# A change to a kernel

A Trainium2 kernel in raw Bass. Each change is traced through the code before it is run; then its result is given, and at the end why.

## The inputs

From the reference program:

~~~python
D_MODEL = 1024
BATCH = 1
SEQ = 256
DEPTH = 1
N_META = 16
BLOCK = 128
PAD_FRONT = BLOCK - N_META
N_HEADS = 8
QK_NOPE = 64
QK_ROPE = 32
V_DIM = 64
Q_LORA = 256
KV_LORA = 128
ROPE_THETA = 10000.0
ATTN_SCALE = (QK_NOPE + QK_ROPE) ** -0.5
ATTN_WIDTH = N_HEADS * V_DIM
CONV_DIM = 512
CONV_GROUPS = 8
CONV_W = 3
MIX_WIDTH = ATTN_WIDTH + CONV_DIM
IN_COLS = Q_LORA + KV_LORA + QK_ROPE + 3 * CONV_DIM
SPLITS = [Q_LORA, Q_LORA + KV_LORA, Q_LORA + KV_LORA + QK_ROPE,
          Q_LORA + KV_LORA + QK_ROPE + CONV_DIM, Q_LORA + KV_LORA + QK_ROPE + 2 * CONV_DIM]
N_GROUPS = 4
EXPERTS_PER_GROUP = 8
N_EXPERTS = N_GROUPS * EXPERTS_PER_GROUP
TOP_K = 2
D_FF = 256
EPS = 1e-6
NEG_INF = -1e30
POOL_WIDTH = 512
POOL_WINDOWS = (2, 4, 8, 16)
N_POOL_GROUPS = len(POOL_WINDOWS)
POOL_GROUP = POOL_WIDTH // N_POOL_GROUPS
N_Q_HEADS = 8
N_KV_HEADS = 2
HEAD_DIM = 64
Q_GROUP = N_Q_HEADS // N_KV_HEADS
Q_WIDTH = N_Q_HEADS * HEAD_DIM
KV_WIDTH = N_KV_HEADS * HEAD_DIM
def setup_inputs(seed=0):
    out = dict(first_inputs(seed))
    for name, value in second_inputs(seed + 1).items():
        if name != "x":
            out[name + "_2"] = value
    return out
def setup_inputs(seed=0):
    import zlib
    import numpy as np
    out = dict(_drawn_inputs(seed))
    spreads = {}
    factors = {'b_group_router': 4.423,
     'b_expert_router': 2.716,
     'norm_mix_2': 3.51,
     'pool_scale_2': 4.219,
     'sink_2': 64.0,
     'norm_ffn_2': 8.0}
    for name, (base, spread) in spreads.items():
        noise = np.random.default_rng([zlib.crc32(name.encode()), seed]).standard_normal(out[name].shape)
        drawn = base * np.exp(spread * noise) if base else spread * noise
        out[name] = __import__('jax').numpy.asarray(drawn.astype(out[name].dtype))
    for name, factor in factors.items():
        out[name] = (out[name] * factor).astype(out[name].dtype)
    return out
~~~

## The kernel

This version passes the check below. Parts that the changes do not touch are left out, as marked.

~~~python
from contextlib import ExitStack
import concourse.bass as bass
from concourse import mybir
F32 = mybir.dt.float32
F32R = mybir.dt.float32r
I32 = mybir.dt.int32
ALU = mybir.AluOpType
ACT = mybir.ActivationFunctionType
AX = mybir.AxisListType
P = 128
D = 1024
DT = D // P
TOK = 256
NT = TOK // P
# ... lines 15 to 26 left out
GROUPS, PER_GROUP, EXPERTS, FF = 4, 8, 32, 256
CAP = 32
PAIRS = PER_GROUP // 4
# ... lines 30 to 39 left out
SLOT = 2048
WORK = 17408
B1 = 17
Q_SLOT = 4
SPLIT1 = 12
MOE_GROUP = PAIRS * Q_SLOTS
B2 = 21
FFN_SLOTS = 3 * F2T // 2
SH_GATE, SH_UP, SH_DOWN = B1 - 3, B1 - 2, B1 - 1
MOE_AT = B1 - 3
SHARED_GROUP = 1
SH_GATE_AT = MOE_AT
UP_BEHIND, TURNED_BEHIND, DOWN_BEHIND = 2, 1, 7
# ... lines 53 to 59 stand in the diff
AGAIN_AT = ASIDE_END + SLOTS
AGAIN_END = AGAIN_AT + AGAIN
ASIDE_FROM = WORK - ASIDE_WORK * SLOT
STREAM = B1 + GROUPS * MOE_GROUP + B2 + FFN_SLOTS
C_ID = 0
C_FREQ = C_ID + P
C_POS = C_FREQ + ROPE // 2
# ... lines 67 to 77 left out
V_GMIX = 0
V_GQ = V_GMIX + DT
# ... lines 80 to 82 left out
V_GCONV = V_GATT + CT
V_GFFN = V_GCONV + CT
V_GMIX2 = V_GFFN + DT
V_GFFN2 = V_GMIX2 + DT
V_PSC = V_GFFN2 + DT
# ... lines 88 to 98 left out
def two_blocks(nc, x, meta, consts, small, gains, positions, stream, out):
    ctx = ExitStack()
    with ctx:
# ... lines 102 to 105 left out
        ring = sb("ring", [P, SLOTS, SLOT])
# ... lines 107 to 110 left out
        extra = sb("extra", [P, EXTRA, SLOT])
        extra_r = nc.alloc_sbuf_tensor_at("extra_r", [P, EXTRA, SLOT], F32R, offset=nc.sbuf_base - 4 * EXTRA * SLOT)
# ... lines 113 to 126 left out
        xh = halved(single[:, rows_at:], NT, D)
        xl = halved(single[:, rows_at + NT * D:], NT, D)
        sel = halved(single[:, rows_at + 2 * NT * D:], NT, PER_GROUP * CAP)
        selT = halved(single[:, rows_at + 2 * NT * D + NT * PER_GROUP * CAP:], PAIRS, TOK)
        assert rows_at + 2 * NT * D + NT * PER_GROUP * CAP + PAIRS * TOK == 3 * SLOT
# ... lines 132 to 139 left out
        def cut(*shape, dt=F32):
            n = 1
            for s in shape:
                n *= s
            a = (work if dt is F32 else work_r)[:, top[0]:top[0] + n]
            top[0] += n
            assert top[0] <= WORK, top
            if len(shape) == 2:
                return a.rearrange("p (a b) -> p a b", b=shape[1])
            return a
        ps = ctx.enter_context(nc.psum_tensor("ps", [P, 8, 512], F32))
# ... lines 151 to 199 left out
        sg_s, hs_tok, hs = (late[:, i * NT * FF:(i + 1) * NT * FF].rearrange("p (a b) -> p a b", b=w)
                            for i, w in enumerate((FF, FF, TOK)))
        sg = cut(FF)
        htok = cut(FF)
        hid = turned_w[:, 2 * SLOT:2 * SLOT + FF].rearrange("p (a b) -> p a b", b=P)
        logit = cut(NT, GROUPS + EXPERTS)
        rankp = cut(NT, EXPERTS)
# ... lines 207 to 212 stand in the diff
        xn2 = cut(NT, D)
        squares_at = top[0]
        at_hi, at_lo = cut(CT, TOK, dt=F32R), cut(CT, TOK, dt=F32R)
        squares = work[:, squares_at:squares_at + NT * D].rearrange("p (a b) -> p a b", b=D)
        yp_hi, yp_lo = cut(4, TOK, dt=F32R), cut(4, TOK, dt=F32R)
        q2T = cut(CT, TOK)
# ... lines 219 to 243 left out
        ssb, msb, rsb = scol(2), scol(2), scol(2)
# ... lines 245 to 256 left out
        const_in, const2_in, gain_in = sem("const_in"), sem("const2_in"), sem("gain_in")
        full = [sem(f"slot_full{i}") for i in range(SLOTS)]
        full2 = [sem(f"slot2_full{i}") for i in range(SLOTS)]
        used, split_used = sem("slots_used"), sem("split_used")
        names = """init ss_done rs_done xn_done turn_ps turn_act turn_dve z_ps z_sb rz_done zn_done kr_done
            conv_ps gc_sb conv_done convg_done mrg_high t3_ps c_sb kr_sb q_ps q_sb kn_ps kn_sb v_ps v_sb qr_done
            qt_ps qt_act qt_dve s_ps pad_done cu_done nm_done e_done p_done pt_ps pt_sb o_ps sq_done ssm_ps msm_done
            rsm_done mix_ps mix_done h1_done xh_done xl_done hst_ps hst_sb lg_ps route_a route_b
            chosen_done rank_ps rounds_done sgu_ps ssg_done hs_done cms_done gmix_done gmoe_done dve_step pool_step sin_in tab_done
            sel_done rank_step st_ps st_sb xg_ps xg_act xg_dve gu_ps sg_done ht_done ht_ps hid_done y_ps yh_done yl_done
# ... lines 267 to 270 left out
        def is_aside(n):
            return ASIDE_AT <= n < ASIDE_END or AGAIN_AT <= n < AGAIN_END
        def aside_number(n):
            return n - ASIDE_AT - 1 if n < ASIDE_END else n - AGAIN_AT
        def ring_number(n):
            return n if n < ASIDE_AT else n - ASIDE if n < AGAIN_AT else n - ASIDE - AGAIN
        def ring_entry(r):
            return r if r < ASIDE_AT else r + ASIDE if r + ASIDE < AGAIN_AT else r + ASIDE + AGAIN
        def home(n):
            if not is_aside(n):
                return ring[:, ring_number(n) % SLOTS, :]
            i = aside_number(n)
            if i < 0:
# ... lines 284 to 291 stand in the diff
            return work[:, at:at + SLOT]
        def slot_ready(eng, n):
            if n == ASIDE_AT:
# ... lines 295 to 302 stand in the diff
                eng.wait_ge(full[ring_number(n) % SLOTS], 16 * (ring_number(n) // SLOTS + 1))
        def count2(n):
            return 16 * (n // SLOTS + 2 + (1 if n % SLOTS < AGAIN else 0))
        def split_slot(k):
            if k < SPLIT1:
                n = k if k < Q_SLOT else k + 2
# ... lines 309 to 316 left out
        def split_high_half(act, k, half):
# ... lines 318 to 323 left out
            act.activation(w_hi[k % HIGHS][:, a], ring[:, place, a], ACT.Copy).then_inc(s["whi_done"], 1)
        def split_low_half(dve, k, half):
# ... lines 326 to 328 left out
            dve.tensor_tensor(ring_r[:, place, a], ring[:, place, a], w_hi[k % HIGHS][:, a].bitcast(F32), ALU.subtract
# ... lines 330 to 335 left out
        def entry_at(n):
            if n < MOE_AT or n > SH_DOWN_AT:
# ... lines 338 to 354 left out
        def attention_out(act, hp):
            act.wait_ge(s["o_ps"], 4 * (hp + 1))
            act.activation(mrg_hi[:, hp, :], ps[:, 6 + hp % 2, 0:TOK], ACT.Copy, scale=vec[:, V_GATT + hp:V_GATT + hp + 1])
            act.activation(sq[:, hp, :], ps[:, 6 + hp % 2, 0:TOK], ACT.Square).then_inc(s["sq_done"], 1)
        def attention_low(dve, hp):
            dve.wait_ge(s["sq_done"], CT + hp + 1)
            dve.scalar_tensor_tensor(mrg_lo[:, hp, :], ps[:, 6 + hp % 2, 0:TOK], vec[:, V_GATT + hp:V_GATT + hp + 1],
                                     mrg_hi[:, hp, :].bitcast(F32), ALU.mult, ALU.subtract).then_inc(s["att_low"], 1)
        def attention2_out(act, hp):
            act.wait_ge(s["o2_ps"], 4 * (hp + 1))
            act.activation(at_hi[:, hp, :], ps[:, 6 + hp % 2, 0:TOK], ACT.Copy).then_inc(s["o2_sb"], 1)
        def attention2_low(dve, hp):
            dve.wait_ge(s["o2_sb"], hp + 1)
            dve.tensor_tensor(at_lo[:, hp, :], ps[:, 6 + hp % 2, 0:TOK], at_hi[:, hp, :].bitcast(F32), ALU.subtract
# ... lines 369 to 371 left out
        def q2_high(act, c):
            act.wait_ge(s["q2_sb"], c + 1)
            for hd in (2 * c, 2 * c + 1):
                rows = q2_rows(hd, 0)
                last = act.activation(q2_split[rows, hd, :], q2T[rows, c, :], ACT.Copy)
            last.then_inc(s["qk_high"], 1)
        def q2_low(dve, c):
            dve.wait_ge(s["qk_high"], c + 1)
            for hd in (2 * c, 2 * c + 1):
                rows = q2_rows(hd, 0)
                last = dve.tensor_tensor(q2_split[q2_rows(hd, 1), hd, :], q2T[rows, c, :], q2_split[rows, hd, :].bitcast(F32),
                                         ALU.subtract)
            last.then_inc(s["qk_low"], 1)
        def k2_high(act, kv):
            act.wait_ge(s["q2_sb"], CT + 1)
            rows = slice(kv * HD, (kv + 1) * HD)
            for other in (kv, 1 - kv):
                act.activation(k2_split[other * HD:(other + 1) * HD, kv, :], k2T[rows, :], ACT.Copy).then_inc(s["qk_high"], 1)
        def k2_low(dve, kv):
# ... lines 391 to 393 left out
            for odd in (kv, 1 - kv):
                to = slice(odd * HD, (odd + 1) * HD)
                last = dve.tensor_tensor(k2_split[to, 2 + 2 * kv + odd, :], k2T[rows, :], k2_split[rows, kv, :].bitcast(F32),
                                         ALU.subtract)
# ... lines 398 to 417 left out
        @block.sync
        def _(sp):
            sp.dma_start(cst[:, 0:C_FIRST], consts[:, 0:C_FIRST]).then_inc(x_in, 16)
            sp.dma_start(h[:, 0, :], x[0:P, :]).then_inc(x_in, 16)
            sp.dma_start(h[:, 1, :], x[P:TOK, :]).then_inc(x1_in, 16)
            for n in range(2):
# ... lines 424 to 431 stand in the diff
                    if n >= AGAIN_AT:
                        sp.wait_ge(used, aside[1] + n - AGAIN_AT + 1)
                    if n == aside[5]:
                        sp.wait_ge(s["conv_done"], CT)
                    if n == aside[4]:
                        sp.wait_ge(s["convg_done"], CT)
                    if n == aside[1]:
                        sp.wait_ge(s["o_ps"], 2 * HEADS)
                    if n == aside[6]:
                        sp.wait_ge(s["mix_ps"], 2 * NT)
                    if n == aside[8]:
                        sp.wait_ge(s["h1_done"], 2 * NT)
                    if n == aside[9]:
# ... lines 445 to 450 stand in the diff
                    sp.dma_start(home(n), stream[entry_at(n)]).then_inc(x1_in if n == aside[0] else full2[aside_number(n)], 16)
                    continue
                gone = ring_entry(ring_number(n) - SLOTS)
                if 0 <= gone < Q_SLOT:
                    sp.wait_ge(split_used, gone + 1)
                elif gone == SPLIT1 + 1:
                    sp.wait_ge(s["mix_ps"], 2 * NT)
                elif Q_SLOT + 2 <= gone < SPLIT1 + 1:
                    sp.wait_ge(split_used, gone - 2 + 1)
                elif gone >= 0:
                    sp.wait_ge(used, gone + 1)
                sp.dma_start(home(n), stream[entry_at(n)]).then_inc(full[ring_number(n) % SLOTS], 16)
            sp.wait_ge(s["rounds_done"], 1)
            rounds = sp.value_load(rounds_i[0:1, 0:1], min_val=1, max_val=ROUNDS)
            with sp.Fori(LOOPED, rounds * GROUPS) as it:
                g = sp.snap(it % GROUPS)
                for k in range(MOE_GROUP):
                    n = B1 + LOOPED * MOE_GROUP + k
                    sp.wait_ge(used, it * MOE_GROUP + (B1 + k - SLOTS + 1))
                    sp.dma_start(home(n), stream[bass.ds(g * MOE_GROUP + B1 + k, 1)].rearrange("a p f -> p (a f)")
                                 ).then_inc(full[ring_number(n) % SLOTS], 16)
            sp.dma_start(gain[:], gains[:, 1, :]).then_inc(gain_in, 16)
            for n in range(B2 + FFN_SLOTS):
                if n < SLOTS:
                    sp.wait_ge(used, rounds * (GROUPS * MOE_GROUP) + (B1 + n - SLOTS + 1))
                else:
                    sp.wait_ge(split_used, SPLIT1 + n - SLOTS + 1)
                sp.dma_start(ring[:, place2(n), :], stream[B1 + GROUPS * MOE_GROUP + n]
                             ).then_inc(full2[n % SLOTS], 16)
            for n in range(2):
                sp.wait_ge(s["y_done"], n + 1)
                sp.dma_start(out[0:P, n * 512:(n + 1) * 512], xn2[:, 0, n * 512:(n + 1) * 512]).then_inc(out_st, 16)
            sp.wait_ge(s["y_left"], 1)
            sp.dma_start(out[P:TOK, 512:D], xn2[:, 1, 512:D]).then_inc(out_st, 16)
            sp.wait_ge(out_st, 16 * 2 * NT)
        @block.scalar
        def _(act):
            act.dma_start(meta_raw, meta).then_inc(x_in, 16)
            act.dma_start(vec[:, 0:V_RB], small[:, 0:V_RB]).then_inc(const_in, 16)
            act.dma_start(pos_i[:], positions).then_inc(const_in, 16)
            act.wait_ge(s["init"], 2)
            act.activation(conv_scale[:, 0:1], conv_scale[:, 0:1], ACT.Copy)
            act.wait_ge(const_in, 32)
            for t in range(DT):
                act.wait_ge(s["turn_ps"], t + 1)
                act.activation(x_hi[:, t, :], ps[:, t, 0:COLS], ACT.Copy,
                               scale=vec[:, V_GMIX + t:V_GMIX + t + 1]).then_inc(s["turn_act"], 1)
# ... lines 498 to 507 left out
            act.wait_ge(s["rs_done"], 1)
            for i, m, _ in TILES:
                act.wait_ge(s["z_ps"], i + 1)
                rs = rsx[0:m, i:i + 1]
                act.activation(zsq[0:m, i, 0:KVL], ps[0:m, i, QL:QL + KVL], ACT.Square, scale=rs, accum_out=ssz[0:m, i:i + 1])
                if i:
                    act.activation(zsq[0:m, i, KVL:KVL + QL], ps[0:m, i, 0:QL], ACT.Square, scale=rs,
                                   accum_out=ssz[0:m, 2 + i:3 + i])
                q0 = 0 if i else QL
                act.activation(zt[0:m, i, q0:ZA], ps[0:m, i, q0:ZA], ACT.Copy, scale=rs).then_inc(s["z_sb"], 1)
            act.wait_ge(s["z_ps"], 4)
            act.activation(rs_row, ps[:, 6, 0:COLS], ACT.Copy).then_inc(s["z_sb"], 1)
# ... lines 520 to 524 left out
            def conv_gate(m):
# ... lines 526 to 528 left out
                act.activation(gct[:, m % 2, 0:TOK + 2], ps[:, conv_bank(m, 0), 0:TOK + 2], ACT.Copy).then_inc(s["gc_sb"], 1)
# ... lines 530 to 536 left out
            for f in range(QL // P):
                act.activation(cqT[:, f, :], ps[:, 1, f * TOK:(f + 1) * TOK], ACT.Copy,
                               scale=vec[:, V_GQ + f:V_GQ + f + 1]).then_inc(s["c_sb"], 1)
            act.wait_ge(s["t3_ps"], 2)
            act.activation(ckvT, ps[:, 2, 0:COLS], ACT.Copy, scale=vec[:, V_GKV:V_GKV + 1]).then_inc(s["c_sb"], 1)
            act.wait_ge(s["t3_ps"], 3)
            act.activation(kT[NOPE:QKD, :, :], ps[NOPE:QKD, 0, 0:COLS].unsqueeze(1).to_broadcast([ROPE, HEADS, COLS]),
                           ACT.Copy).then_inc(s["kr_sb"], 1)
# ... lines 545 to 547 left out
            for i in range(NT):
                act.wait_ge(s["q_ps"], i + 1)
                act.activation(qtok[:, i, :], two_banks(4 + 2 * i)[:, 0:HEADS * QKD], ACT.Copy).then_inc(s["q_sb"], 1)
            act.wait_ge(s["pad_done"], 1)
            for i, m in enumerate((P, P, META)):
                act.wait_ge(s["v_ps"], i + 1)
                act.activation(v1[i][0:m, :].rearrange("p (a j b) -> p a j b", j=3, b=VD)[:, :, 0:3:2, :],
                               ps[0:m, 4 + i, :].rearrange("p (a j b) -> p a j b", j=2, b=VD), ACT.Copy
                               ).then_inc(s["v_sb"], 1)
            for hp in range(0, HEADS // 2, 2):
                act.wait_ge(s["qt_ps"], hp + 1)
                act.activation(qT[0:QKD, 2 * hp:2 * hp + 2, :], ps[0:QKD, qt_bank(hp), :].rearrange("p (a b) -> p a b", b=TOK),
                               ACT.Copy).then_inc(s["qt_act"], 1)
            split_high(act, 7)
            def conv_high(m):
                act.activation(mrg_hi[:, CT + m, :], mrg[:, m, :], ACT.Copy,
                               scale=vec[:, V_GCONV + m:V_GCONV + m + 1]).then_inc(s["mrg_high"], 1)
# ... lines 565 to 589 left out
            for u in range(2 * HEADS + 1):
                if u < 2 * HEADS:
                    nk = META + P if u % 2 == 0 else COLS
                    act.wait_ge(s["nm_done"], u + 1)
                    act.activation(pm1[:, u % 3, 0:nk], pm1[:, u % 3, 0:nk], ACT.Exp, bias=nmx[:, u:u + 1], scale=-1.0,
                                   accum_out=psum_[:, u:u + 1]).then_inc(s["e_done"], 1)
                if u:
# ... lines 597 to 601 left out
                    act.activation(pt1[:, w % 2, 0:full_k], ps[:, 3 + w % 2, 0:full_k], ACT.Copy)
                    act.activation(pt1[0:META, w % 2, full_k:full_k + P], ps[0:META, 3 + w % 2, full_k:full_k + P],
                                   ACT.Copy).then_inc(s["pt_sb"], 1)
                    if FILL <= w < FILL + 4 * NT and (w - FILL) % 2:
                        j = (w - FILL) // 2
                        act.wait_ge(s["cm_ps"], j + 1)
                        act.activation(cmix[:, j, :], ps[:, share_bank(j), :], ACT.Copy).then_inc(s["cm_sb"], 1)
# ... lines 609 to 611 left out
                act.wait_ge(s["mix_done"], 2 * i + 2)
                act.activation(two_banks(2 * i), mix[:, i, :], ACT.Square, accum_out=ssa[:, i:i + 1]).then_inc(s["ss_done"], 1)
            for t in range(DT):
                act.wait_ge(s["turn_ps"], 8 + 2 * (t // 4 + 1))
                act.activation(tT[:, t, 0:P], ps[:, 4 + t // 4, (t % 4) * P:(t % 4 + 1) * P], ACT.Copy,
                               scale=vec[:, V_GFFN + t:V_GFFN + t + 1]).then_inc(s["turn_act"], 1)
            act.wait_ge(s["turn_act"], 8 + DT)
# ... lines 619 to 627 stand in the diff
            act.activation(route[:, 12, 0:NT], route[:, 12, 0:NT], ACT.Exp).then_inc(s["route_b"], 1)
            def shared_silu():
                act.wait_ge(s["sgu_ps"], NT)
                for i in range(NT):
                    act.activation(sg_s[:, i, :], ps[:, 3, i * FF:(i + 1) * FF], ACT.Silu, scale=rsb[:, i:i + 1]
                                   ).then_inc(s["ssg_done"], 1)
            def column_half(n):
# ... lines 635 to 640 left out
            def moe_group(it, first=False, ending=False):
                for t in (0, 1, 4, 5):
                    act.wait_ge(s["xg_ps"], it * (DT // 2) + (t // 2 + 1))
                    act.activation(xg[:, t, :], ps[:, gather_bank(t), (t % 2) * TOK:(t % 2 + 1) * TOK], ACT.Copy,
                                   scale=vec[:, V_GFFN + t:V_GFFN + t + 1]).then_inc(s["xg_act"], 1)
                if first:
                    act.wait_ge(s["rounds_done"], 1)
# ... lines 648 to 654 stand in the diff
                    for n in range(2):
                        act.wait_ge(s["y_ps"], it * (2 * PAIRS) + (2 * p + n + 1))
                        act.activation(yh[:, n * 512:(n + 1) * 512], ps[:, 6 + n, :], ACT.Copy,
                                       scale=wsl[:, p:p + 1]).then_inc(s["yh_done"], 1)
            for g in range(LOOPED):
                moe_group(g, g == 0)
# ... lines 661 to 663 left out
            with act.Fori(LOOPED, final) as it:
                moe_group(it)
# ... lines 666 to 676 left out
            for t in range(DT):
                act.wait_ge(s["turn_ps"], 16 + t + 1)
                act.activation(u_hi[:, t, :], ps[:, t, 0:TOK], ACT.Copy,
                               scale=vec[:, V_GMIX2 + t:V_GMIX2 + t + 1]).then_inc(s["turn_act"], 1)
# ... lines 681 to 685 left out
            act.activation(row2, ps[:, 7, 0:TOK], ACT.Copy).then_inc(s["z2_sb"], 1)
# ... lines 687 to 695 left out
            def values_out():
                act.wait_ge(s["v2_ps"], 1)
                for i in range(NT):
                    for j in (0, 2):
                        last = act.activation(v2[:, i, :].rearrange("p (a j b) -> p a j b", j=3, b=HD)[:, :, j, :],
                                              ps[:, 6, i * P:(i + 1) * P].rearrange("p (a b) -> p a b", b=HD), ACT.Copy,
                                              scale=rsd[:, i:i + 1])
                last.then_inc(s["v2_sb"], 1)
            for u in range(2 * HEADS + 1):
                if u < 2 * HEADS:
                    hd = u // 2
                    act.wait_ge(s["nm2_done"], u + 1)
                    act.activation(pm2[:, u % 3, :], pm2[:, u % 3, :], ACT.Exp, bias=nmx[:, u:u + 1], scale=-1.0,
# ... lines 709 to 711 left out
                if u:
                    w = u - 1
                    act.wait_ge(s["pt2_ps"], w + 1)
                    act.activation(pt2[:, w % 2, :], ps[:, 4 + w % 2, 0:TOK], ACT.Copy).then_inc(s["pt2_sb"], 1)
# ... lines 716 to 723 left out
            for m in range(4):
                act.wait_ge(s["yp_ps"], m + 1)
                act.activation(yp_hi[:, m, :], ps[:, (4, 5, 0, 1)[m], 0:TOK], ACT.Copy,
                               scale=vec[:, V_PSC + m:V_PSC + m + 1]).then_inc(s["yp_sb"], 1)
# ... lines 728 to 730 left out
            for m in range(DT):
# ... lines 732 to 734 left out
                act.activation(mg_hi[:, m, :], gate[:, m, 0:TOK], ACT.Copy).then_inc(s["mg_high"], 1)
# ... lines 736 to 743 left out
            for t in range(DT):
                act.wait_ge(s["turn_ps"], 24 + t + 1)
                act.activation(u_hi[:, t, :], ps[:, turned_bank(t), 0:TOK], ACT.Copy,
                               scale=vec[:, V_GFFN2 + t:V_GFFN2 + t + 1]).then_inc(s["turn_act"], 1)
# ... lines 748 to 753 left out
            for m in range(F2T):
                act.wait_ge(s["f_ps"], m + 1)
                act.activation(fpart[:, m % 2, :].rearrange("p (a b) -> p a b", b=TOK), ffn_banks(m)[:, :, TOK:2 * TOK], ACT.Copy
                               ).then_inc(s["fsg_done"], 1)
                if m == 0:
                    act.wait_ge(s["z2_ps"], 6)
                    act.activation(row2, ps[:, 3, 0:TOK], ACT.Copy).then_inc(s["z2_sb"], 1)
                share_high(m, 0)
                act.wait_ge(s["fh_sum"], 3 * m + 2)
                act.activation(fsg[:, m % 4, :], fsum[:, m % 2, 0:TOK], ACT.Silu).then_inc(s["fsg_done"], 1)
                share_high(m, 1)
                act.wait_ge(s["fh_sum"], 3 * m + 3)
                act.activation(fh_hi[:, m % 4, :], fh[:, m % 4, :], ACT.Copy).then_inc(s["fh_high"], 1)
# ... lines 767 to 771 left out
            def result(i, n):
                act.wait_ge(s["rs_done"], 11 + i + 1)
                a = column_half(n)
                act.wait_ge(s["hg_done"], 2 * i + n + 1)
                act.activation(xn2[:, i, a], xn2[:, i, a], ACT.Copy, scale=rsf[:, i:i + 1]).then_inc(s["y_done"], 1)
# ... lines 777 to 785 left out
        def _(pool):
# ... lines 787 to 802 left out
            rstd(ssx, msx, rsx, D, s["rs_done"])
# ... lines 804 to 832 left out
            for k, (ss, ms, rs) in enumerate(((ssa, msa, rsa), (ssb, msb, rsb))):
                for i in range(NT):
                    pool.wait_ge(s["ss_done"], 1 + NT * k + i + 1)
                    rstd(ss[:, i:i + 1], ms[:, i:i + 1], rs[:, i:i + 1], D, s["rs_done"])
            pool.wait_ge(used, AGAIN_END)
# ... lines 838 to 843 left out
            def rstd_halves(count, ss, ms, ms2, rs):
# ... lines 845 to 849 left out
                power(ms2, rs).then_inc(s["rs_done"], 1)
# ... lines 851 to 858 left out
            for c, w in enumerate(POOL_WINDOWS):
# ... lines 860 to 874 left out
                pool.tensor_tensor(dp[:, c, :], dp[:, c, :], zp[:, c, PAD:PAD + TOK], ALU.subtract).then_inc(s["dp_done"], 1)
# ... lines 876 to 884 left out
        def _(dve):
            steps = [0]
            def link(ins):
                ins.then_inc(s["dve_step"], 1)
                steps[0] += 1
                dve.wait_ge(s["dve_step"], steps[0])
# ... lines 891 to 895 left out
            dve.wait_ge(const_in, 32)
            for t in range(DT):
                dve.wait_ge(s["turn_act"], t + 1)
                dve.scalar_tensor_tensor(x_lo[:, t, :], ps[:, t, 0:COLS], vec[:, V_GMIX + t:V_GMIX + t + 1],
                                         x_hi[:, t, :].bitcast(F32), ALU.mult, ALU.subtract).then_inc(s["turn_dve"], 1)
# ... lines 901 to 921 left out
            dve.wait_ge(s["rs_done"], 1)
# ... lines 923 to 930 left out
            def rope(x1, x2, cos, sin, o1, o2, temps):
# ... lines 932 to 936 left out
                dve.tensor_tensor(o1, a, b, ALU.subtract)
# ... lines 938 to 994 left out
            def conv_low(m):
                dve.wait_ge(s["mrg_high"], m + 1)
                dve.scalar_tensor_tensor(mrg_lo[:, CT + m, :], mrg[:, m, :], vec[:, V_GCONV + m:V_GCONV + m + 1],
                                         mrg_hi[:, CT + m, :].bitcast(F32), ALU.mult, ALU.subtract
# ... lines 999 to 1056 left out
            def added(i):
                dve.wait_ge(s["rs_done"], 1 + i + 1)
# ... lines 1059 to 1080 left out
                return a.unsqueeze(2).to_broadcast([P, NT, w])
            def first_max(x, k, w):
                link(dve.tensor_reduce(rt_(k, 1), x, AX.X, ALU.max))
                for i in range(NT):
                    last = dve.scalar_tensor_tensor(rt_(k + 2, w)[:, i, :], x[:, i, :], rt_(k, 1)[:, i:i + 1],
                                                    cst[:, C_DESC:C_DESC + w], ALU.is_equal, ALU.mult)
                link(last)
# ... lines 1088 to 1095 stand in the diff
                                                ALU.mult, ALU.add)
            link(last)
            gl, el = logit[:, :, 0:GROUPS], logit[:, :, GROUPS:W]
            gmax, group = first_max(gl, 2, GROUPS)
            dve.tensor_tensor(rt_(1, GROUPS), gl, wide(gmax, GROUPS), ALU.subtract).then_inc(s["route_a"], 1)
            link(dve.tensor_scalar(rt_(7, GROUPS), group, BIG, -BIG, ALU.mult, ALU.add))
            em = rt_(8, EXPERTS)
            link(dve.tensor_tensor(em.rearrange("p a (b c) -> p a b c", c=PER_GROUP),
                                   el.rearrange("p a (b c) -> p a b c", c=PER_GROUP),
                                   rt_(7, GROUPS).unsqueeze(3).to_broadcast([P, NT, GROUPS, PER_GROUP]), ALU.add))
            m1, h1 = first_max(em, 13, EXPERTS)
            link(dve.scalar_tensor_tensor(rt_(9, EXPERTS), h1, -2 * BIG, em, ALU.mult, ALU.add))
# ... lines 1108 to 1120 stand in the diff
            def weights_and_rounds():
                dve.wait_ge(s["route_b"], 1)
                link(dve.tensor_reduce(rt_(0, 1), rt_(1, GROUPS), AX.X, ALU.add))
                dve.wait_ge(s["route_b"], 2)
                link(dve.tensor_scalar(rt_(10, 1), rt_(12, 1), 1.0, None, ALU.add))
                link(dve.tensor_tensor(rt_(10, 1), rt_(10, 1), rt_(0, 1), ALU.mult))
                link(dve.reciprocal(rt_(10, 1), rt_(10, 1)))
# ... lines 1128 to 1136 left out
                link(dve.tensor_scalar(cnt[:, 5:6], cnt[:, 4:5], float(GROUPS), -1.0, ALU.mult, ALU.add))
                dve.tensor_copy(rounds_i[:], cnt[:, 4:6]).then_inc(s["rounds_done"], 1)
            def select(ranks):
                for i in range(NT):
                    last = dve.tensor_tensor(
                        halves(sel[:, i, :], CAP), ranks[:, i, :].unsqueeze(2).to_broadcast([P, PER_GROUP, CAP]),
                        cst[:, C_IOTA:C_IOTA + CAP].unsqueeze(1).to_broadcast([P, PER_GROUP, CAP]), ALU.is_equal)
# ... lines 1144 to 1150 stand in the diff
                    dve.wait_ge(s["sgu_ps"], 2 * NT)
                    dve.scalar_tensor_tensor(hs_tok[:, i, :], ps[:, 5, i * FF:(i + 1) * FF], rsb[:, i:i + 1], sg_s[:, i, :],
                                             ALU.mult, ALU.mult).then_inc(s["hs_done"], 1)
            def shared_rows():
                dve.wait_ge(s["hst_ps"], 1)
                dve.tensor_copy(hs, halves(ps[:, 5, :], TOK)).then_inc(s["hst_sb"], 1)
# ... lines 1157 to 1162 left out
            def moe_group(it, ranks=None, ahead=None, first=False, shared=False, ending=False):
                for t in (2, 6):
                    dve.wait_ge(s["xg_ps"], it * (DT // 2) + (t // 2 + 1))
                    dve.tensor_tensor(xg[:, t:t + 2, :], halves(ps[:, gather_bank(t), :], TOK),
                                      vec[:, V_GFFN + t:V_GFFN + t + 2].unsqueeze(2).to_broadcast([P, 2, TOK]),
                                      ALU.mult).then_inc(s["xg_dve"], 1)
# ... lines 1169 to 1187 stand in the diff
                        dve.wait_ge(s["sel_done"], it + 1)
                        dve.tensor_scalar(ranks, ranks, -float(CAP), None, ALU.add).then_inc(s["rank_step"], 1)
                        dve.wait_ge(s["rank_step"], it + 1)
                        select(ahead)
                    for n in range(2):
                        dve.wait_ge(s["yh_done"], it * (2 * PAIRS) + (2 * p + n + 1))
                        dve.scalar_tensor_tensor(yl[:, n * 512:(n + 1) * 512], ps[:, 6 + n, :], wsl[:, p:p + 1],
                                                 yh[:, n * 512:(n + 1) * 512].bitcast(F32), ALU.mult, ALU.subtract
                                                 ).then_inc(s["yl_done"], 1)
# ... lines 1197 to 1202 stand in the diff
            dve.tensor_scalar(nsink, vec[:, V_SINK:V_SINK + HEADS], -1.0, None, ALU.mult)
            with dve.Fori(LOOPED, final) as it:
                g = dve.snap(it % GROUPS)
                after = dve.snap((it + 1) % GROUPS)
                moe_group(it, rankp[:, :, bass.ds(g * PER_GROUP, PER_GROUP)],
                          rankp[:, :, bass.ds(after * PER_GROUP, PER_GROUP)])
# ... lines 1209 to 1214 left out
            for i in range(NT):
                dve.wait_ge(s["rs_done"], 5 + i + 1)
# ... lines 1217 to 1221 left out
            for t in range(DT):
                dve.wait_ge(s["turn_act"], 16 + t + 1)
                dve.scalar_tensor_tensor(u_lo[:, t, :], ps[:, t, 0:TOK], vec[:, V_GMIX2 + t:V_GMIX2 + t + 1],
                                         u_hi[:, t, :].bitcast(F32), ALU.mult, ALU.subtract).then_inc(s["turn_dve"], 1)
            split_low(dve, SPLIT1)
            split_low_half(dve, SPLIT1 + 1, 0)
            for i in range(NT):
                dve.wait_ge(s["rs_done"], 7 + i + 1)
# ... lines 1230 to 1282 left out
            for m in range(4):
                dve.wait_ge(s["yp_sb"], m + 1)
                dve.scalar_tensor_tensor(yp_lo[:, m, :], ps[:, (4, 5, 0, 1)[m], 0:TOK], vec[:, V_PSC + m:V_PSC + m + 1],
                                         yp_hi[:, m, :].bitcast(F32), ALU.mult, ALU.subtract).then_inc(s["yp_low"], 1)
            for m in range(DT):
# ... lines 1288 to 1296 left out
                dve.tensor_tensor(mg_lo[:, m, :], gate[:, m, 0:TOK], mg_hi[:, m, :].bitcast(F32), ALU.subtract
# ... lines 1298 to 1305 left out
            for t in range(DT):
                dve.wait_ge(s["turn_act"], 24 + t + 1)
                dve.scalar_tensor_tensor(u_lo[:, t, :], ps[:, turned_bank(t), 0:TOK], vec[:, V_GFFN2 + t:V_GFFN2 + t + 1],
                                         u_hi[:, t, :].bitcast(F32), ALU.mult, ALU.subtract).then_inc(s["turn_dve"], 1)
            for i in range(NT):
                dve.wait_ge(s["rs_done"], 9 + i + 1)
# ... lines 1312 to 1318 left out
            for m in range(F2T):
# ... lines 1320 to 1332 left out
                dve.tensor_tensor(fh_lo[:, m % 4, :], fh[:, m % 4, :], fh_hi[:, m % 4, :].bitcast(F32), ALU.subtract
# ... lines 1334 to 1344 left out
            dve.wait_ge(s["rs_done"], 11 + NT)
# ... lines 1346 to 1348 left out
        def _(pe):
            def mm(o, lhsT, rhs, start, stop, **kw):
                return pe.matmul(o, lhsT, rhs, start=start, stop=stop, **kw)
# ... lines 1352 to 1466 left out
            for hp in range(HEADS // 2):
                for j in range(2):
                    for i in range(NT):
                        last = turn(ps[0:QKD, qt_bank(hp), j * TOK + i * P:j * TOK + (i + 1) * P],
                                    qtok[:, i, (2 * hp + j) * QKD:(2 * hp + j + 1) * QKD])
                        if hp == j == i == 0:
                            last.then_inc(used, Q_SLOT + 2)
# ... lines 1474 to 1486 left out
            def turn_probs(u):
# ... lines 1488 to 1490 left out
                elif u == 0:
# ... lines 1492 to 1521 left out
            for u in range(2 * HEADS):
# ... lines 1523 to 1532 left out
                elif f == 4 * NT:
# ... lines 1534 to 1568 left out
            for i in range(NT):
# ... lines 1570 to 1580 left out
                for t in range(DT):
# ... lines 1582 to 1588 left out
                    if i == t == 0:
                        last.then_inc(used, B1 - 3 - Q_SLOT - 2)
                last.then_inc(s["lg_ps"], 1)
            def shared_gate(i, some):
                for t in some:
                    last = mm(ps[:, 3, i * FF:(i + 1) * FF], tT[:, t, i * P:(i + 1) * P],
                              home(SH_GATE_AT)[:, t * FF:(t + 1) * FF], i == t == 0, t == DT - 1, skip_group_check=True)
# ... lines 1596 to 1606 left out
            shared_gate(1, range(GATE_AHEAD, DT)).then_inc(used, 1)
            def shared_up(some):
                slot_ready(pe, SH_UP_AT)
                for t in some:
                    for i in range(NT):
                        last = mm(ps[:, 5, i * FF:(i + 1) * FF], tT[:, t, i * P:(i + 1) * P],
                                  home(SH_UP_AT)[:, t * FF:(t + 1) * FF], i == t == 0, t == DT - 1, skip_group_check=True)
                        if t == DT - 1:
                            last.then_inc(s["sgu_ps"], 1)
            def shared_turned():
                pe.wait_ge(s["hs_done"], NT)
                for f in range(FF // P):
# ... lines 1619 to 1621 left out
            def shared_down():
                slot_ready(pe, SH_DOWN_AT)
                pe.wait_ge(s["hst_sb"], 1)
                for i in range(NT):
                    for n in range(2):
                        for f in range(2):
# ... lines 1628 to 1630 left out
                            if i == n == f == 0:
                                last.then_inc(used, 1)
            def moe_group(it, g, moe_slot, freed, first=False, shared=False, ending=False):
                def keep_warm(p):
                    if ending and p == PAIRS - 1:
                        idle_products(ps[:, 5, :], xh[:, 0, 0:P], xh[:, 0, 0:512], 4)
                def split_scatter(p):
                    return ending and p == PAIRS - 1
                pe.wait_ge(s["sel_done"], it + 1)
                if first:
                    pe.wait_ge(s["xh_done"], NT)
                def gather(chunks):
                    for t in chunks:
                        for i in range(NT):
                            begin = mm(ps[:, gather_bank(t), (t % 2) * TOK:(t % 2 + 1) * TOK], xh[:, i, t * P:(t + 1) * P],
                                       sel[:, i, :], t % 2 == i == 0, False, skip_group_check=True)
                    if first and 0 in chunks:
                        pe.wait_ge(s["xl_done"], NT)
                    for t in chunks:
                        for i in range(NT):
                            last = mm(ps[:, gather_bank(t), (t % 2) * TOK:(t % 2 + 1) * TOK], xl[:, i, t * P:(t + 1) * P],
                                      sel[:, i, :], False, i == NT - 1, skip_group_check=True)
                        if t % 2:
                            last.then_inc(s["xg_ps"], 1)
                gather(range(4))
                def places():
                    if first:
                        pe.wait_ge(s["rounds_done"], 1)
                    for p in range(PAIRS):
                        for i in range(NT):
# ... lines 1661 to 1670 stand in the diff
                        pe.wait_ge(s["xg_act"], it * 4 + (t + 1 if t < 2 else t - 1))
                    elif t in (2, 6):
                        pe.wait_ge(s["xg_dve"], it * 2 + (1 if t == 2 else 2))
                def gate_up(p):
                    for t in range(DT):
                        keep_warm(p)
                        w = moe_slot(p * Q_SLOTS + t)
                        if p == 0:
                            if t == 0:
                                pe.wait_ge(s["xg_act"], it * 4 + 2)
                            gathered(t)
                        for e in range(4):
                            last = mm(ps[e * CAP:(e + 1) * CAP, 4, :], xg[:, t, p * P + e * CAP:p * P + (e + 1) * CAP],
                                      w[:, e * 2 * FF:(e + 1) * 2 * FF], t == 0, t == DT - 1)
                            if first and p == t == e == 0:
                                last.then_inc(s["sgu_ps"], 1)
                            if shared and p == e == 0 and t == UP_BEHIND + 1:
                                last.then_inc(freed, 1)
                            if t < DT - 1 and e == 3:
                                last.then_inc(freed, 1)
                        if t in (1, 3) and p == 0:
# ... lines 1692 to 1697 stand in the diff
                            shared_turned()
                    last.then_inc(s["gu_ps"], 1)
                    if shared and p:
                        shared_down()
                def turn_hidden(p):
                    pe.wait_ge(s["ht_done"], it * PAIRS + (p + 1))
                    for j in range(FF // P):
                        last = turn(ps[:, 5, j * P:(j + 1) * P], htok[:, j * P:(j + 1) * P])
# ... lines 1706 to 1708 left out
                def down(p):
                    pe.wait_ge(s["hid_done"], it * PAIRS + (p + 1))
                    for n in range(2):
                        for j in range(FF // P):
# ... lines 1713 to 1724 left out
                def scatter(p, n, tiles=range(NT)):
                    pe.wait_ge(s["yl_done"], it * (2 * PAIRS) + 2 * p + n + 1)
                    if first and p == 0 and n:
                        pe.wait_ge(s["ssg_done"], NT)
                    for i in tiles:
# ... lines 1730 to 1733 left out
                                end.then_inc(freed, 1)
                        if ending and p == PAIRS - 1 and (n or i):
                            end.then_inc(s["moe_done"], 1)
                for p in range(PAIRS):
                    gate_up(p)
                    if p == 0:
# ... lines 1740 to 1746 stand in the diff
            def early_slot(g):
                def ready(k):
                    n = MOE_AT + 1 + g * MOE_GROUP + k
                    if g == SHARED_GROUP:
                        n += (k > UP_BEHIND) + (k > Q_SLOTS + DOWN_BEHIND)
                    slot_ready(pe, n)
                    return home(n)
                return ready
            def moe_slot(it):
                def ready(k):
                    n = B1 - ASIDE - AGAIN + k
                    pe.wait_ge(full[n % SLOTS], it * (16 * MOE_GROUP // SLOTS) + 16 * (n // SLOTS + 1))
                    return ring[:, n % SLOTS, :]
                return ready
            for g in range(LOOPED):
                moe_group(g, g, early_slot(g), used, g == 0, g == SHARED_GROUP)
# ... lines 1763 to 1765 left out
            with pe.Fori(LOOPED, final) as it:
                g = pe.snap(it % GROUPS)
                moe_group(it, g, moe_slot(it), used)
            moe_group(final, GROUPS - 1, moe_slot(final), used, ending=True)
# ... lines 1770 to 1810 left out
            def scores2(u):
# ... lines 1812 to 1816 left out
                elif u == 12:
# ... lines 1818 to 2082 left out
~~~

## The check

Each version is built for the chip and then run in the instruction-level simulator with its race detector on. The run must end, and the outputs must be finite and agree with the reference within bounds. A version can fail by a data race, a semaphore race, a deadlock, NaN or inf, wrong values, a read of memory that it has not written, or a refusal by the build. The simulator fills memory that was never written with NaN and refuses most reads of bytes that still belong to an earlier tile.

## Change 1, to the kernel above

~~~diff
--- before.py
+++ after.py
@@ -53,7 +53,7 @@
 UP_STEP, GATE_AHEAD = 2, 3
 SH_UP_AT = MOE_AT + 1 + SHARED_GROUP * MOE_GROUP + UP_BEHIND + 1
 SH_DOWN_AT = SH_UP_AT + Q_SLOTS + DOWN_BEHIND - UP_BEHIND + 1
-ASIDE, ASIDE_WORK, EXTRA = 12, 6, 2
+ASIDE, ASIDE_WORK, EXTRA = 13, 6, 2
 ASIDE_AT = MOE_AT + SLOTS
 ASIDE_END = ASIDE_AT + ASIDE
 AGAIN = 8
@@ -207,6 +207,7 @@
         comb = cut(NT, EXPERTS)
         chosen = cut(NT, EXPERTS)
         wsl = cut(PAIRS)
+        rsp = cut(PAIRS)
         cnt = cut(EXPERTS)
         assert top[0] <= ASIDE_FROM
         top[0] = 0
@@ -284,8 +285,10 @@
                 return yields[:]
             if n < ASIDE_END and i == AGAIN:
                 return beside[:]
+            if n < ASIDE_END and i == AGAIN + 1:
+                return h[:].rearrange("p a b -> p (a b)")
             if i > AGAIN:
-                return extra[:, i - AGAIN - 1, :]
+                return extra[:, i - AGAIN - 2, :]
             if i in (5, 6):
                 return turned_w[:, (i - 5) * SLOT:(i - 4) * SLOT]
             at = ASIDE_FROM + (i + 1 if i < 5 else 0) * SLOT
@@ -295,8 +298,8 @@
                 eng.wait_ge(x1_in, 32)
             elif n == ASIDE_AT + 1 + AGAIN:
                 eng.wait_ge(x_in, 64)
-            elif ASIDE_END - EXTRA <= n < ASIDE_END:
-                eng.wait_ge(const_in, 64)
+            elif ASIDE_END - EXTRA - 1 <= n < ASIDE_END:
+                eng.wait_ge(const_in, 80)
             elif is_aside(n):
                 eng.wait_ge(full2[aside_number(n)], 16 if n < ASIDE_END else 32)
             else:
@@ -424,8 +427,8 @@
                 sp.dma_start(ring[:, n, 0:4 * ZA], stream[n][:, 0:4 * ZA]).then_inc(full[n], 16)
             sp.dma_start(vec[:, V_RB:], small[:, V_RB:]).then_inc(const2_in, 16)
             aside = range(ASIDE_AT, ASIDE_END)
-            order = [*range(2, 11), *aside[10:], *range(11, MOE_AT + 4), aside[5], aside[4], MOE_AT + 4, MOE_AT + 5, *aside[1:4]]
-            order += [MOE_AT + 6, MOE_AT + 7, *aside[6:8], aside[0], aside[9], aside[8]]
+            order = [*range(2, 11), *aside[11:], *range(11, MOE_AT + 4), aside[5], aside[4], MOE_AT + 4, MOE_AT + 5, *aside[1:4]]
+            order += [MOE_AT + 6, MOE_AT + 7, *aside[6:8], aside[0], aside[9], aside[8], aside[10]]
             order += list(range(ASIDE_END, B1 + LOOPED * MOE_GROUP))
             for n in order:
                 if is_aside(n):
@@ -445,6 +448,8 @@
                         sp.wait_ge(s["gmix_done"], NT)
                         sp.dma_start(home(n), stream[entry_at(n)]).then_inc(x_in, 16)
                         continue
+                    if n == aside[10]:
+                        sp.wait_ge(s["xl_done"], NT)
                     if n in aside[10:]:
                         sp.dma_start(home(n), stream[entry_at(n)]).then_inc(const_in, 16)
                         continue
@@ -619,9 +624,7 @@
             for i in range(NT):
                 act.wait_ge(s["h1_done"], 2 * i + 2)
                 act.activation(two_banks(4 - 2 * i), h[:, i, :], ACT.Square, accum_out=ssb[:, i:i + 1]).then_inc(s["ss_done"], 1)
-            for i in range(NT):
-                act.wait_ge(s["rs_done"], 3 + i + 1)
-                act.activation(xh[:, i, :], h[:, i, :], ACT.Copy, scale=rsb[:, i:i + 1]).then_inc(s["xh_done"], 1)
+                act.activation(xh[:, i, :], h[:, i, :], ACT.Copy).then_inc(s["xh_done"], 1)
             act.wait_ge(s["route_a"], 1)
             act.activation(route[:, 1, 0:NT * GROUPS], route[:, 1, 0:NT * GROUPS], ACT.Exp).then_inc(s["route_b"], 1)
             act.wait_ge(s["route_a"], 2)
@@ -648,7 +651,9 @@
                     shared_silu()
                 for p in range(PAIRS):
                     act.wait_ge(s["gu_ps"], it * PAIRS + (p + 1))
-                    act.activation(sg, ps[:, 4, 0:FF], ACT.Silu).then_inc(s["sg_done"], 1)
+                    if p == 0:
+                        act.wait_ge(s["st_sb"], it * 3 + 1)
+                    act.activation(sg, ps[:, 4, 0:FF], ACT.Silu, scale=rsp[:, p:p + 1]).then_inc(s["sg_done"], 1)
                     act.wait_ge(s["ht_ps"], it * PAIRS + (p + 1))
                     act.activation(hid, ps[:, 5, 0:FF].rearrange("p (a b) -> p a b", b=P), ACT.Copy
                                    ).then_inc(s["hid_done"], 1)
@@ -1088,8 +1093,13 @@
                 link(dve.tensor_reduce(rt_(k + 3, 1), rt_(k + 2, w), AX.X, ALU.max))
                 link(dve.tensor_tensor(rt_(k + 4, w), rt_(k + 2, w), wide(rt_(k + 3, 1), w), ALU.is_equal))
                 return rt_(k, 1), rt_(k + 4, w)
+            def low_rows(i):
+                dve.wait_ge(s["xh_done"], i + 1)
+                dve.tensor_tensor(xl[:, i, :], h[:, i, :], xh[:, i, :].bitcast(F32), ALU.subtract).then_inc(s["xl_done"], 1)
             W = GROUPS + EXPERTS
             for i in range(NT):
+                if i:
+                    low_rows(0)
                 dve.wait_ge(s["lg_ps"], i + 1)
                 dve.wait_ge(s["rs_done"], 3 + i + 1)
                 last = dve.scalar_tensor_tensor(logit[:, i, :], ps[:, i, 0:W], rsb[:, i:i + 1], vec[:, V_RB:V_RB + W],
@@ -1108,13 +1118,9 @@
             m2, h2 = first_max(rt_(9, EXPERTS), 18, EXPERTS)
             dve.tensor_tensor(rt_(12, 1), m2, m1, ALU.subtract).then_inc(s["route_a"], 1)
             dve.tensor_tensor(chosen, h1, h2, ALU.add).then_inc(s["chosen_done"], 1)
-            def low_rows(i):
-                dve.wait_ge(s["xh_done"], i + 1)
-                dve.scalar_tensor_tensor(xl[:, i, :], h[:, i, :], rsb[:, i:i + 1], xh[:, i, :].bitcast(F32),
-                                         ALU.mult, ALU.subtract).then_inc(s["xl_done"], 1)
             dve.wait_ge(s["chosen_done"], 1)
             link(dve.tensor_scalar(rankp[:, :, 0:EXPERTS], chosen, -1e4, 1e4, ALU.mult, ALU.add))
-            low_rows(0)
+            low_rows(1)
             dve.wait_ge(s["rank_ps"], 1)
             link(dve.tensor_tensor(rankp[:, :, 0:EXPERTS], rankp[:, :, 0:EXPERTS], halves(ps[:, 2, 0:NT * EXPERTS], EXPERTS),
                                    ALU.add))
@@ -1144,7 +1150,6 @@
                 last.then_inc(s["sel_done"], 1)
                 return last
             select(rankp[:, :, 0:PER_GROUP])
-            low_rows(1)
             def shared_hidden():
                 for i in range(NT):
                     dve.wait_ge(s["ssg_done"], i + 1)
@@ -1169,19 +1174,24 @@
                 if first:
                     weights_and_rounds()
                 def places():
-                    dve.wait_ge(s["st_ps"], it * 2 + 1)
+                    dve.wait_ge(s["st_ps"], it * 3 + 2)
                     dve.tensor_copy(selT[:, 0:PAIRS, :], halves(ps[:, 6, :], TOK)).then_inc(s["st_sb"], 1)
-                    dve.wait_ge(s["st_ps"], it * 2 + 2)
+                    dve.wait_ge(s["st_ps"], it * 3 + 3)
                     for e in range(4):
                         last = dve.tensor_copy(wsl[e * CAP:(e + 1) * CAP, :], ps[e * CAP:(e + 1) * CAP, 7, e:4 * PAIRS:4])
                     last.then_inc(s["st_sb"], 1)
+                dve.wait_ge(s["st_ps"], it * 3 + 1)
+                dve.tensor_copy(rsp, ps[:, 7, 4 * PAIRS:5 * PAIRS]).then_inc(s["st_sb"], 1)
                 for p in range(PAIRS):
+                    if p == 0:
+                        dve.wait_ge(s["st_sb"], it * 3 + 1)
                     if shared and p == 0:
                         shared_hidden()
                     if shared and p:
                         shared_rows()
                     dve.wait_ge(s["sg_done"], it * PAIRS + (p + 1))
-                    dve.tensor_tensor(htok, sg, ps[:, 4, FF:2 * FF], ALU.mult).then_inc(s["ht_done"], 1)
+                    dve.scalar_tensor_tensor(htok, ps[:, 4, FF:2 * FF], rsp[:, p:p + 1], sg, ALU.mult, ALU.mult
+                                             ).then_inc(s["ht_done"], 1)
                     if p == 0:
                         places()
                     if p == 0 and ahead is not None:
@@ -1197,6 +1207,10 @@
             for g in range(LOOPED):
                 moe_group(g, rankp[:, :, g * PER_GROUP:(g + 1) * PER_GROUP],
                           rankp[:, :, (g + 1) * PER_GROUP:(g + 2) * PER_GROUP], g == 0, g == SHARED_GROUP)
+            dve.wait_ge(used, ASIDE_AT + 10 + 1)
+            for i in range(NT):
+                last = dve.tensor_tensor(h[:, i, :], xh[:, i, :].bitcast(F32), xl[:, i, :].bitcast(F32), ALU.add)
+            link(last)
             dve.wait_ge(s["rounds_done"], 1)
             rounds = dve.value_load(rounds_i[0:1, 0:1], min_val=1, max_val=ROUNDS)
             final = dve.value_load(rounds_i[0:1, 1:2], min_val=GROUPS - 1, max_val=GROUPS * ROUNDS - 1)
@@ -1661,10 +1675,17 @@
                             last = turn(ps[:, 6, p * TOK + i * P:p * TOK + (i + 1) * P],
                                         sel[:, i, p * P:(p + 1) * P].bitcast(F32))
                     last.then_inc(s["st_ps"], 1)
+                    pe.wait_ge(s["st_sb"], it * 3 + 1)
                     for p in range(PAIRS):
                         for i in range(NT):
                             last = mm(ps[:, 7, 4 * p:4 * p + 4], sel[:, i, p * P:(p + 1) * P].bitcast(F32),
                                       comb[:, i, bass.ds(g * PER_GROUP + 4 * p, 4)], i == 0, i == NT - 1)
+                    last.then_inc(s["st_ps"], 1)
+                def place_scales():
+                    for p in range(PAIRS):
+                        for i in range(NT):
+                            last = mm(ps[:, 7, 4 * PAIRS + p:4 * PAIRS + p + 1], sel[:, i, p * P:(p + 1) * P].bitcast(F32),
+                                      rsb[:, i:i + 1], i == 0, i == NT - 1)
                     last.then_inc(s["st_ps"], 1)
                 def gathered(t):
                     if t in (0, 1, 4, 5):
@@ -1692,6 +1713,8 @@
                             gather((t + 3, t + 4))
                         if t == 1 and p:
                             scatter(p - 1, 1)
+                        if t == DT - 2 and p == 0:
+                            place_scales()
                         if shared and p == 0 and UP_BEHIND <= t < UP_BEHIND + DT // UP_STEP:
                             shared_up(range((t - UP_BEHIND) * UP_STEP, (t - UP_BEHIND + 1) * UP_STEP))
                         if shared and p and t == TURNED_BEHIND:
@@ -1740,7 +1763,7 @@
                         places()
                     turn_hidden(p)
                     if p == 0:
-                        pe.wait_ge(s["st_sb"], it * 2 + 2)
+                        pe.wait_ge(s["st_sb"], it * 3 + 3)
                     down(p)
                     scatter(p, 0, (1,) if split_scatter(p) else range(NT))
                 scatter(PAIRS - 1, 1)
~~~

### Trace

1. Hunks, in order.
- Constants: `ASIDE` 12 to 13. This moves `ASIDE_END`, `AGAIN_AT`, `AGAIN_END`, `ring_number` and `ring_entry`.
- New `rsp = cut(PAIRS)`, two columns of work.
- `home`: aside index 9 becomes `h`; `extra` serves indices 10 and 11.
- `slot_ready`: the last three asides wait `const_in` 80.
- Load order: `aside[11:]` early, `aside[10]` last, behind `xl_done`.
- ACT: `xh` is an unscaled copy of `h`; Silu takes scale `rsp` behind `st_sb`.
- DVE: `low_rows` is moved and unscaled; `rsp` is copied from bank 7; `htok` is scaled; `st_ps` counts 3 per group; `h` is rebuilt after the static groups.
- PE: `place_scales` writes bank 7 columns 8 and 9; `st_sb` waits count 3 per group.

2. Constants. `order` has to list every ring entry from 2 on below `ASIDE_AT`, and its last is `MOE_AT + 7`, so SLOTS = 8. `MOE_AT = 14`. One slot of gate/up holds 4 experts × 2 × 256 = 2048 columns for one t, so eight slots. Down weights need 2 × 1024 = 2048 columns per expert, so four more. Q_SLOTS is 12 and MOE_GROUP is 24. Now `ASIDE_AT` = 22, `ASIDE_END` = 35, `AGAIN_AT` = 43, `AGAIN_END` = 51. Before, the last three were 34, 42 and 50.

3. Homes. Entry 31 gives i = 8, `beside`. Entry 32 gives i = 9, `h`, 2 × 1024 = 2048 columns, equal to SLOT. Entries 33 and 34 give `extra` 0 and 1. The again entries have i = 0..7 and never reach the new branch. `const_in` receives two ACT loads and three aside loads, 5 × 16 = 80, so 80 means all have landed. Closed.

4. Is `h` free when entry 32 lands? The load waits `xl_done` 2. `low_rows(1)` waits `xh_done` 2, behind ACT's squares and copies of `h`. It also stands after the `lg_ps` waits, which follow the products of `tT`, made from the turned `h`. Closed by `sp.wait_ge(s["xl_done"], NT)`.

5. Is `h` rebuilt safely? Entry 32 is group 0, k = 17 (n = 15 + k). DVE waits `used` 33 = 22 + 10 + 1. Initial increments are 6 + 8 + 1 = 15, then one per entry in order, so 33 follows the use of entry 32. The sum of `xh` and `xl` restores `h`, and `link(last)` waits for it. Closed.

6. `rsp` handshake. PE at t = 6, p = 0 issues `place_scales`, incrementing `st_ps` to 3·it + 1. DVE copies, `st_sb` 3·it + 1; ACT and DVE wait for that before using `rsp`. PE then waits the same value before writing bank 7 with `comb`. `places` brings `st_ps` to +2 and +3 and `st_sb` to +3. For it = 0 the values are 1, 2, 3; for it = 1 they are 4, 5, 6; for the last group the same step holds. No cycle: PE waits for nothing in `place_scales`, and DVE's earlier gather copies are complete because `gathered(6)` waits for `xg_dve`. The next group's overwrite of `rsp` follows DVE's `sg_done` wait for p = 1, so ACT has finished reading.

7. PSUM bits in bank 7. Each p has its own start and stop and completes before the next start clears the bits; the data stays, as the Trainium skill's PSUM page states. A zero `rsp` for an empty slot gives Silu(0), finite. `rsb` is complete because `select` came after DVE's `rs_done` waits, and PE waited `sel_done`. The `rsp` scale is a [P,1] operand in SBUF, legal for both engines. Closed. `gather_bank` is left out; the waits at t = 4, 5 and 6 cover all gather copies before `place_scales`.

8. Ring arithmetic in the dynamic loop. `moe_slot` for k = 0 has n = 17 − 21 = −4, slot 4, threshold it·48 + 0, at it = 3: 144. The load is entry 89, ring number 68, slot 4, ninth fill, 144. It agrees. `place2` is left out.

9. Which static entries changed kind? Entry 34 moved from ring to aside. Entry 42 was the first again entry, with its own home in `work`; now `is_aside(42)` is false, as 42 < 43. Its ring number is 42 − 13 = 29, slot 5. Entry 42 is `SH_UP_AT` = 14 + 1 + 24 + 2 + 1 = 42. Who refills slot 5, and when?

10. The next ring number on slot 5 is 37, entry 37 + 21 = 58. In the SP loop, `gone = ring_entry(ring_number(58) - SLOTS)` = ring_entry(29) = 42, since 29 + 13 = 42 < 43. So SP waits `used` 43 and then starts the DMA into slot 5. Entries 51 to 57 need only `used` 36 to 42.

11. When does `used` reach 43? Group 0 starts at 15. Its 24 entries give 39, since `freed` is incremented inside `moe_group` once per entry and the later thresholds need exactly that. Part of those increments stand in left-out lines of `turn_hidden` and `down`, but all come before group 1 starts. Group 1, p = 0: t = 0, e = 3 gives 40; t = 1 gives 41; t = 2 gives 42. At t = 3 the line `if shared and p == e == 0 and t == UP_BEHIND + 1: last.then_inc(freed, 1)` gives 43 on the first product.

12. When does PE last read entry 42? `shared_up` runs after the expert products for 2 ≤ t < 2 + 8 // 2 = 6, two chunks each: t = 2 reads chunks 0 and 1, t = 3 chunks 2 and 3, t = 4 chunks 4 and 5, t = 5 chunks 6 and 7. All read `home(SH_UP_AT)`. So `used` = 43 is reached with chunks 2 to 7 unread.

13. Could something else hold the DMA back? Its only wait is `used` 43, and the SP waits before it are all lower. PE's `slot_ready` calls for later entries concern loads issued before or after, not an order of entry 58 behind the reads. Before the change, entry 42 lay in `work` and no load waited for 43 to overwrite it: entry 57 waited 42 (gone 41), entry 58 waited 51 (gone 50). The early increment was harmless there and is not now.

14. A similar early release in `shared_down`: entry 60, increment on its first product. The t = 7 entry, 59, has no increment of its own in `gate_up`, so this increment reaches only 60, and releasing entry 60 needs 61. No fault there.

15. Weighing. The scale and `h` changes close. The shifted window puts the shared up weights in ring slot 5, whose refill by entry 58 is released at t = 3 while PE reads the slot until t = 5. No semaphore orders that DMA write with those reads on any schedule. The race detector should report it first; wrong shared-expert values would be the later effect. The forecast is a data race in SBUF.

Verdict before the run: it fails with a data race (chance of passing: 8 in 100).

### Result

The version failed with a data race.

~~~text
RaceCondition: Single-core race (core 0)
WRITE(ring) without proper synchronization with prior op READ(ring) which is PE instruction #908, but this WRITE is only synchronized with PE instructions through #895. The current op is SDMA packets on HWDGE queue of SP (qSPDynamicHW) engines 0,1,2,3,4,5,6,7,8,9,10,11,12,13,14,15 (#62 on engine 0).
Prior Instruction I-4324 :  PE Matmult out=[dt.float32@ps_set+2816:[[4096, 128], [1, 256]]] in=[dt.float32@ring_set+10752:[[16384, 128], [1, 256]], dt.float32@work_54_set+640:[[17408, 128], [1, 128]]] start_tensor_calc=False stop_tensor_calc=False tile_size=(128, 128) tile_position=(0, 0) 
Current Instruction I-166 :  SP DMACopy wait:S[slots_used]>=43 out=[dt.float32@ring_set+10240:[[16384, 128], [1, 2048]]] in=[dt.float32@stream_dram_set+15466496:[[2048, 128], [1, 2048]]] queue=qSPDynamicHW mode=Copy oob_is_err=True cce_op=AluOpType.bypass single_packet=False ant_dge_precooked=True  update:S[slot_full5]+=16
~~~

## Trying a fix

Steps 9 to 13 found it. The message's DMA waits for `slots_used` 43 and writes slot 5, ring column 10240. PE #908 reads column 10752, chunk 2, i = 1; #895 is the first product at t = 3. The refill must also await the last `shared_up` product.

~~~diff
--- before.py
+++ after.py
@@ -465,4 +465,6 @@
                 elif gone >= 0:
                     sp.wait_ge(used, gone + 1)
+                    if gone == SH_UP_AT:
+                        sp.wait_ge(s["sgu_ps"], 2 * NT)
                 sp.dma_start(home(n), stream[entry_at(n)]).then_inc(full[ring_number(n) % SLOTS], 16)
             sp.wait_ge(s["rounds_done"], 1)
~~~

`sgu_ps` 4 is DVE's own signal that the up products are complete, so entry 58 now lands behind every read of entry 42. Moving the `used` increment would not help: t = 3's own increment reaches 43. Entry 58 is first needed at p = 1, t = 6, after `shared_up`, so no cycle appears. The left-out `place2` and later users of `extra` could still hide a fault of the shifted window. Chance of passing: 80 in 100.

The patched version passed the check.

The passing run shows no race on the refill of entry 42's slot and correct outputs in the simulator; it was not run on a chip. The patch cures the fault: the refill waits for the last product that reads the up weights. It holds that load, and the loads that SP issues after it, until `shared_up` is complete. That `sgu_ps` stands at 4 there rests partly on left-out increments; the printed DVE wait for `2 * NT` supports it.

## Why change 1 failed

The rule comes from the code and the message: the waits of a load that overwrites a slot must together cover the slot's last read. The increment at `t == UP_BEHIND + 1` comes before that read. In the first kernel the home of entry 42 in `work` protected it, since no load waited for 43 to overwrite it.

The result on a chip could be wrong too: the DMA waits only for that count, and the Trainium skill's architecture page says that the engines synchronize only through semaphores, so up weights can be replaced under PE. Not run on a chip.

The trace in hindsight. The forecast was right, and steps 9 to 12 decided it. The list in step 9 is short by entry 50, which turned from a ring entry into the last again entry; the fault does not rest on it. Step 2 inferred SLOTS = 8, which the stride 16384 confirms, and Q_SLOTS = 12. Step 8 took `it` as 3 without a printed `LOOPED`. Steps 11 and 14 rested partly on increments in left-out lines; the failure bears out step 11's count. The patched version leaves the lines for `rsp`, `h` and `shared_down` as they were, and its pass supports the closings on them in the simulator.

To carry over. When a change shifts which entries live in a ring and which have their own buffer, recompute the home of each entry whose release is counted before its last read, and find the load that this count lets through.
